# A change to a kernel

A Trainium2 kernel in raw Bass. Each change is traced through the code before it is run; then its result is given, and at the end why.

## The inputs

From the reference program:

~~~python
D_MODEL = 2048
BATCH = 1
SEQ = 256
DEPTH = 1
DEC_BATCH = 1
DEC_SEQ = 64
PAST_LEN = 256
CHUNK = 64
Q_BLOCK = 128
ATT_HEADS = 8
ATT_HD = 64
ATT_WIDTH = ATT_HEADS * 2 * ATT_HD
ROPE_DIM = ATT_HD // 4
ROPE_THETA = 500000.0
SSM_WIDTH = D_MODEL - ATT_WIDTH
SSM_P = 16
SSM_GROUPS = SSM_WIDTH // SSM_P
SSM_N = 64
DT_MIN = 0.001
DT_MAX = 0.1
IN_WIDTH = 3 * ATT_WIDTH + SSM_WIDTH
PEER_HEADS = 8
PEER_KEYS = 128
PEER_EXPERTS = PEER_KEYS * PEER_KEYS
PEER_QDIM = 256
PEER_HALF = PEER_QDIM // 2
PEER_TOPK = 16
PEER_BLOCK = 128
EPS = 1e-6
NEG_INF = -1e30
kernel_name = 'hymba_diffattn_s5_peer_stream_step'
~~~

The reference program's inputs, by name, type and shape:

~~~text
x_prompt: float32 [1, 256, 2048]
x_sample: float32 [1, 64, 2048]
cache_k: float32 [1, 1, 256, 8, 2, 64]
cache_v: float32 [1, 1, 256, 8, 128]
state_ssm_re: float32 [1, 1, 64, 64]
state_ssm_im: float32 [1, 1, 64, 64]
norm1_g: float32 [1, 2048]
w_in: float32 [1, 2048, 4096]
q_norm_g: float32 [1, 64]
k_norm_g: float32 [1, 64]
lambda_q1: float32 [1, 64]
lambda_k1: float32 [1, 64]
lambda_q2: float32 [1, 64]
lambda_k2: float32 [1, 64]
subln_g: float32 [1, 128]
ssm_a_re: float32 [1, 64, 64]
ssm_a_im: float32 [1, 64, 64]
ssm_log_dt: float32 [1, 64]
ssm_b_re: float32 [1, 64, 64, 16]
ssm_b_im: float32 [1, 64, 64, 16]
ssm_c_re: float32 [1, 64, 16, 64]
ssm_c_im: float32 [1, 64, 16, 64]
ssm_d: float32 [1, 1024]
w_glu: float32 [1, 1024, 1024]
b_glu: float32 [1, 1024]
w_out: float32 [1, 2048, 2048]
norm2_g: float32 [1, 2048]
w_peer_q: float32 [1, 2048, 2048]
peer_keys: float32 [1, 8, 2, 128, 128]
peer_u: float32 [1, 16384, 2048]
peer_v: float32 [1, 16384, 2048]
~~~

## The kernel

This version passes the check below. Parts that the changes do not touch are left out, as marked.

~~~python
import math
import numpy as np
import concourse.bass as bass
from concourse import mybir
from contextlib import ExitStack
F32 = mybir.dt.float32
F32R = mybir.dt.float32r
BF16 = mybir.dt.bfloat16
U32 = mybir.dt.uint32
I32 = mybir.dt.int32
ALU = mybir.AluOpType
ACT = mybir.ActivationFunctionType
AX = mybir.AxisListType
P = 128
D = 2048
T_PROMPT, T_SAMPLE = 256, 64
T = T_PROMPT + T_SAMPLE
TILES = [(0, 128), (128, 128), (256, 64)]
NT = len(TILES)
DC = D // P
COLS = 512
BLOCK = 2048
HEADS, HD = 8, 64
PAST = 256
SSM_P, GROUPS, SSM_N = 16, 64, 64
GP = GROUPS // 2
STEP = 8
CH_PROMPT, CH_SAMPLE = T_PROMPT // STEP, T_SAMPLE // STEP
CH = CH_PROMPT + CH_SAMPLE
SEG = CH_SAMPLE
SEGS = CH // SEG
PH, PK, TOPK = 8, 128, 16
HC = 2 * PH
EPS = 1e-6
LAM_INIT = 0.8 - 0.6 * math.exp(-0.3 * 0)
SLOTS = 4
SECS = [48, 48, 32]
SECTIONS = len(SECS)
SEC_AT = [sum(SECS[:s]) for s in range(SECTIONS)]
GI = 8
GCH = PK // GI
GT = 16
GTB = T // GT
LOW = -3.0e38
TWO_PI = (6.28125, 0.0019350051879882812, 3.0199159819e-07)
N_IN, N_GLU, N_OUT, N_PQ = 32, 4, 16, 16
B_IN, B_GLU = 0, N_IN
B_OUT = B_GLU + N_GLU
B_PQ = B_OUT + N_OUT
B_EXP = B_PQ + N_PQ
GATE_EXP = 23
GATE_FIRST, GATE_LAST = 25, 45
def gate_batches(block):
    blocks, total = GATE_LAST - GATE_FIRST + 1, T // 4
    return [m for m in range(total) if GATE_FIRST + m * blocks // total == block]
def build(nc, io):
    ctx = ExitStack()
    def sb(name, shape, dt=F32):
        return ctx.enter_context(nc.sbuf_tensor(name, shape, dt))
    def sem(name):
        return ctx.enter_context(nc.semaphore(name))
    with ctx:
        ARENA = 43590
# ... lines 64 to 66 left out
        with ExitStack() as front:
            arena = front.enter_context(nc.sbuf_tensor("arena", [P, ARENA], F32))
            small = front.enter_context(nc.sbuf_tensor("small", [P, 960], F32))
        with ExitStack() as front:
            xT = front.enter_context(nc.sbuf_tensor("xT", [P, DC, T], F32))[:, :, :]
        with ExitStack() as front:
            front.enter_context(nc.sbuf_tensor("arena_before_xn2T", [P, 12288], F32))
            xn2T = front.enter_context(nc.sbuf_tensor("xn2T", [P, DC, T], F32))[:, :, :]
# ... lines 75 to 78 left out
        psum = ctx.enter_context(nc.psum_tensor("psum", [P, 8, COLS], F32))
        used = [0]
        def stat(*dims):
            n = math.prod(dims)
            used[0] += n
            assert used[0] <= 960, used
            r = small[:, used[0] - n:used[0]]
            return r.rearrange("p (a b) -> p a b", a=dims[0]) if len(dims) == 2 else r
        def at(word, *dims):
            n = math.prod(dims)
            assert word + n <= ARENA, (word, dims)
            r = arena[:, word:word + n]
            if len(dims) == 2:
                return r.rearrange("p (a b) -> p a b", a=dims[0])
            if len(dims) == 3:
                return r.rearrange("p (a b c) -> p a b c", a=dims[0], b=dims[1])
            return r
        def spread(ap, *shape):
            return ap.broadcast_to(list(shape))
# ... lines 98 to 112 left out
        WX = [at(17408, GP, 128), at(21504, GP, 128)]
        tmp_big = at(0, GP, 128)
        bbar = [at(4096, 512), at(4608, 512)]
        PWR, PWI = at(14336, 9, GP), at(14624, 9, GP)
# ... lines 117 to 121 left out
        AJR, AJI = at(28160, 8, GP), at(28416, 8, GP)
        CA = [at(29696, GP, 128), at(25600, GP, 128)]
# ... lines 124 to 136 left out
        X = at(0, STEP * 1024)
        dprod = at(6464, GROUPS, SSM_P)
        Xg = at(14336, 2, 1024)
        UG = at(8192, GROUPS, CH)
        FS = at(14336, CH, 2 * GP)
        WTs = at(5440, 2, 512)
        HP = at(0, SEGS * (SEG + 1), 2 * GP).rearrange("p (s c) x -> p s c x", s=SEGS)
# ... lines 144 to 147 left out
        AR, AN = at(43040, SEG, 2 * GP), at(10752, SEG, 2 * GP)
        Y = at(17408, STEP * 1024)
# ... lines 150 to 156 left out
        sc = at(10240, NT, D)
        sc2 = at(16384, 4, PK)
        cand, cand2 = at(18432, PH, 256), at(16384, PH, 256)
        eq_k = at(18432, PH * TOPK, TOPK)
# ... lines 161 to 169 left out
        def ex(word, n, dt=F32):
            r = experts[:, word:word + n]
            return r if dt == F32 else r.bitcast(dt)
        H = ex(0, max(SECS) * T).rearrange("p (i t) -> p i t", i=max(SECS))
        gstream = [ex(15360 + GI * T * i, GI * T) for i in range(2)]
        acc = ex(20480, DC * T).rearrange("p (a b) -> p a b", a=DC)
        g_stage = [ex(20480 + GT * PK * i, GT * PK) for i in range(2)]
        oneB = [ex(24576 + 1024 * i, 1024).rearrange("p (t j) -> p t j", t=8) for i in range(2)]
        oneA = [ex(26624 + 1024 * i, 1024).rearrange("p (t j) -> p t j", t=8) for i in range(2)]
        gT, iT, jT = (ex(15360 + T * i, T) for i in range(3))
        x3 = ex(0, NT * D).rearrange("p (a b) -> p a b", a=NT)
        def a_block(s):
            return B_EXP + 2 * SEC_AT[s]
        def b_block(s, half):
            return a_block(s) + SECS[s] + half * SECS[s] // 2
        xd = x_parts[:, :, :, :].rearrange("p a d t -> p (a d t)").rearrange("p (d c) -> p d c", d=DC)
        LOW_AT = (384, 512, 320)
        def dense_part(p, j, n):
            t0 = LOW_AT[n] if p else TILES[n][0]
            return xd[:, 4 * j:4 * j + 4, t0:t0 + TILES[n][1]]
        def peer_part(p, j, n):
            t0, r = TILES[n]
            return x_parts[:, p, 4 * j:4 * j + 4, t0:t0 + r]
        fold = at(25600, COLS)
        def bank(b, n=COLS):
            return psum[:, b, 0:n]
        names = """consts x0 x1 x2 ssq var std xn tr1 xT x1_hi x1_lo mask ca dk
            slot0 slot1 slot2 slot3 in_mm in_out in_fold u_saved s5in
            lam_e lam s5dt s5exp s5sin s5w k7mm k7out k7st tz v_out k_out
            hvar hstd qk_ready qk_tr qkT  xg cache s_mm s_sm s_mx s_exp w_ready w_tr wT wT_part pv o_out
            ovar ostd o_ready xs ug_tr ug wt_tr wt f_mm f_out hp hc h_out y_mm y_gl y_save y_in0 y_in1
            yT_tr y_hi y_lo glu_mm glu_b glu_s s_ready mix_tr mix_hi mix_lo x_re out_mm out_x bg
            ssq2 var2 std2 xn2 tr2 xn2T keys x_hi qT sc_mm sc_out gmx gex picks pick_tr
            x_lo w_hi w_lo w_used iota_ps eqa one gs_mm gs_out gw0 gw1 gm0 gm1 h_g e_w g_lo g_hi e_o e_acc x_sv x_bk fin_tr fin y_out dve rec""".split()
        S = {n: sem(n) for n in names}
        class Chain:
            def __init__(self, eng, name):
                self.eng, self.sem, self.n = eng, S[name], 0
            def add(self, ins):
                self.n += 1
                ins.then_inc(self.sem, 1)
            def wait(self):
                self.eng.wait_ge(self.sem, self.n)
            def __call__(self, ins):
                self.add(ins)
                self.wait()
        block = ctx.enter_context(nc.Block())
        CONSTS = [(ident[:, :], io["ident"]), (g1, io["norm1_g"]), (g2, io["norm2_g"]),
                  (iota, io["iota"].partition_broadcast(P)), (rope, io["rope"]), (qk_g[:, 0, :], io["q_g"].partition_broadcast(P)),
                  (qk_g[:, 1, :], io["k_g"].partition_broadcast(P)), (sub_g, io["sub_g"].partition_broadcast(P)),
                  (h0[:, 0:GP], io["h0_re"]), (h0[:, GP:], io["h0_im"]), (dmask, io["dmask"]),
                  (skip, io["skip"])] + [
                      (lam_in[:, i, :], io[n].partition_broadcast(P)) for i, n in enumerate(("lq1", "lq2", "lk1", "lk2"))]
        S5IN = [(prm[:, 0, :], io["a_re"]), (prm[:, 1, :], io["a_im"]), (prm[:, 2, :], io["log_dt"])] + [
            (bcin[:, i, :], io[n]) for i, n in enumerate(("b_re", "b_im", "c_re", "c_im"))]
        ALL_CONSTS = 16 * len(CONSTS)
        @block.sync
        def _(sp):
            for n, (t0, r) in enumerate(TILES):
                sp.dma_start(x_tok[0:r, n, :], io["x"][t0:t0 + r, :]).then_inc(S[f"x{n}"], 16)
            def turn(source, first, base, i, free=True):
                for s in range(SLOTS):
                    src = io[source][bass.ds(i * SLOTS + (first + s), 1)].rearrange("o p n -> (o p) n")
                    if free:
                        sp.wait_ge(S["w_lo"], i * (4 * SLOTS) + 4 * (base + s - SLOTS + 1))
                    sp.dma_start(ring[:, s, :], src).then_inc(S[f"slot{s}"], 16)
            sp.wait_ge(S["x2"], 16)
# ... lines 237 to 284 left out
            for n, (t0, r) in enumerate(TILES):
                sp.dma_start(io["x_tmp"][t0:t0 + r, :], x2[0:r, n, :]).then_inc(S["x_sv"], 16)
            with sp.Fori(1, N_PQ // SLOTS) as i:
                turn("w_pq", 0, B_PQ, i)
            for s in range(SECTIONS):
                with sp.Fori(0, SECS[s] // SLOTS) as i:
                    turn("peer_u", SEC_AT[s], a_block(s), i)
                with sp.Fori(0, SECS[s] // SLOTS) as i:
                    turn("peer_v", SEC_AT[s], b_block(s, 0), i)
            sp.wait_ge(S["g_lo"], 2 * PK)
            sp.wait_ge(S["x_sv"], 16 * NT)
            for n, (t0, r) in enumerate(TILES):
                sp.dma_start(x3[0:r, n, :], io["x_tmp"][t0:t0 + r, :]).then_inc(S["x_bk"], 16)
            for n, (t0, r) in enumerate(TILES):
                sp.wait_ge(S["fin"], 4 * (n + 1))
                sp.dma_start(io["y"][t0:t0 + r, :], x3[0:r, n, :]).then_inc(S["y_out"], 16)
            sp.wait_ge(S["y_out"], 16 * NT)
        @block.gpsimd
        def _(pool):
# ... lines 304 to 306 left out
            def low_parts(first, end):
                with pool.Fori(first // SLOTS, end // SLOTS) as i:
                    for k in range(SLOTS):
                        for q in range(4):
                            pool.wait_ge(S["w_hi"], i * (4 * SLOTS) + (4 * k + q + 1))
                            pool.tensor_tensor(w_parts[:, q, 1, :], ring[:, k, 512 * q:512 * (q + 1)], w_parts[:, q, 0, :].bitcast(F32),
                                               ALU.subtract).then_inc(S["w_lo"], 1)
            low_parts(B_IN, B_IN + N_IN)
            pool.wait_ge(S["in_out"], 8 * NT)
# ... lines 316 to 318 left out
            def cols(ap):
                return ap.rearrange("p g (j n) -> p g j n", j=STEP)
            def steps(ap):
                return spread(ap.rearrange("p j g -> p g j").unsqueeze(3), *four)
            def chans(ap):
                return spread(ap.rearrange("p (g n) -> p g n", g=GP).unsqueeze(2), *four)
            rr, ri, cre, cim, ncim = steps(AJR), steps(AJI), chans(bcin[:, 2, :]), chans(bcin[:, 3, :]), chans(nci)
            pool.tensor_tensor(cols(CA[0]), rr, cre, ALU.mult).then_inc(S["ca"], 1)
# ... lines 327 to 351 left out
        def _(act):
# ... lines 353 to 361 left out
            def high_rows(j, part, ready, hi_s, src=None):
                for n, (t0, r) in enumerate(TILES):
                    m = NT * j + n
                    act.wait_ge(S[ready], m + 1)
                    rows = bank(4 + m % 4).rearrange("p (a b) -> p a b", a=4)[:, :, 0:r] if src is None else src[:, 4 * j:4 * j + 4, t0:t0 + r]
                    act.activation(part(0, j, n), rows, ACT.Copy).then_inc(S[hi_s], 1)
            def start_product(block, *rows):
                high_rows(0, *rows)
                high_rows(1, *rows)
                for b in range(1, 4):
                    high(0, block + b)
                    if b < 3:
                        high_rows(b + 1, *rows)
            def high(i, b, turn=SLOTS):
                k = b % SLOTS
                act.wait_ge(S[f"slot{k}"], i * (16 * turn // SLOTS) + 16 * (b // SLOTS + 1))
                for q in range(4):
                    if not (isinstance(i, int) and i == b == 0):
                        act.wait_ge(S["w_used"], i * (4 * turn) + (4 * b + q - 3))
                    act.activation(w_parts[:, q, 0, :], ring[:, k, 512 * q:512 * (q + 1)], ACT.Copy).then_inc(S["w_hi"], 1)
            high(0, B_IN)
            start_product(B_IN, dense_part, "xT", "x1_hi", xT)
# ... lines 384 to 392 left out
            def evac_in(i, c2):
                for n, (t0, r) in enumerate(TILES):
                    dst = proj[0:r, bass.ds(i, 1), n, c2 * COLS:(c2 + 1) * COLS].rearrange("p o n -> p (o n)")
                    act.wait_ge(S["in_mm"], i * (2 * NT) + (c2 * NT + n + 1))
                    act.activation(dst, psum[0:r, 3 * c2 + n, :] if n < 2 else psum[64:128, 3 * c2 + n, :], ACT.Copy).then_inc(S["in_out"], 1)
            for b in range(4, 8):
                high(0, b)
# ... lines 400 to 420 left out
            for n, (t0, r) in enumerate(TILES):
                for j in range(4):
                    act.wait_ge(S["qk_tr"], 4 * n + j + 1)
                    act.activation(qkT[:, 4 * j:4 * j + 4, t0:t0 + r],
                                   bank((4 * n + j) % 8).rearrange("p (a b) -> p a b", a=4)[:, :, 0:r], ACT.Copy).then_inc(S["qkT"], 1)
            keys_of = [128, 256, 320]
            def products_out(parity):
                act.wait_ge(S["k7mm"], parity + 1)
                act.activation(k7.rearrange("p (g c n) -> p c g n", c=2, n=SSM_P)[:, parity],
                               bank(5).rearrange("p (g n) -> p g n", g=GP), ACT.Copy).then_inc(S["k7out"], 1)
            def weights_T(u):
                n, h = divmod(u, HEADS)
                r, kk = TILES[n][1], keys_of[n]
                act.wait_ge(S["w_tr"], u + 1)
                if u >= 2:
                    act.wait_ge(S["pv"], u - 1)
                full = kk // P
                src = bank(4).rearrange("p (a b) -> p a b", a=4)
                act.activation(wT[:, u % 2, 0:full, 0:r], src[:, 0:full, 0:r], ACT.Copy).then_inc(S["wT"], 1)
                if kk % P:
                    act.activation(wT[0:64, u % 2, full, 0:r], src[0:64, full, 0:r], ACT.Copy).then_inc(S["wT_part"], 1)
            for u in range(NT * HEADS):
                n, h = divmod(u, HEADS)
# ... lines 444 to 455 left out
            for k in range(8):
                act.wait_ge(S["ug_tr"], k + 1)
                act.activation(UG[:, 8 * k:8 * k + 8, :], bank(k, 320).rearrange("p (a b) -> p a b", a=8), ACT.Copy).then_inc(S["ug"], 1)
            for q in range(16):
                act.wait_ge(S["wt_tr"], q + 1)
                if q >= 2:
                    act.wait_ge(S["f_mm"], q - 1)
                act.activation(WTs[:, q % 2, :], bank(6 + q % 2), ACT.Copy).then_inc(S["wt"], 1)
                if q in (2, 5, 8):
                    n, r = q // 3, TILES[q // 3][1]
# ... lines 466 to 499 left out
            def queries_out(c):
                act.wait_ge(S["w_used"], 4 * B_PQ + 16 * (c + 1))
                for k in range(4):
                    act.activation(qT[:, 4 * c + k, :], bank(4 * (c % 2) + k, T), ACT.Copy).then_inc(S["qT"], 1)
            def scores_out(c):
                for n, (t0, r) in enumerate(TILES):
                    act.wait_ge(S["sc_mm"], NT * c + n + 1)
                    act.activation(sc[0:r, n, COLS * c:COLS * (c + 1)], psum[0:r, 4 * (c % 2) + n, :], ACT.Copy).then_inc(S["sc_out"], 1)
            for b in range(4, N_PQ):
                high(0, B_PQ + b)
                if b % 4 == 0:
                    queries_out(b // 4 - 1)
                if b > 4 and b % 4 == 1:
                    scores_out(b // 4 - 1)
            high(0, a_block(0))
            queries_out(3)
            def gelu(s, i, k):
                act.wait_ge(S["w_used"], i * 16 + 4 * (a_block(s) + k + 1))
                act.activation(H[:, bass.ds(i * 4 + k, 1), :].rearrange("p o t -> p (o t)"), bank(k % 2, T),
                               ACT.Gelu_apprx_tanh).then_inc(S["h_g"], 1)
            def gates_out(m):
                tb, part = divmod(m, GT // 4)
                if part == 0 and tb >= 2:
                    act.wait_ge(S[f"gw{tb % 2}"], 16 * (tb // 2))
                act.wait_ge(S["gs_mm"], m + 1)
                stage = g_stage[tb % 2].rearrange("p (i t) -> p i t", t=GT)[:, :, 4 * part:4 * part + 4]
                act.activation(stage, bank(2 + m % 3).rearrange("p (t i) -> p i t", t=4), ACT.Copy).then_inc(S["gs_out"], 1)
                if part == GT // 4 - 1:
                    act.wait_ge(S["gs_out"], m + 1)
                    act.dma_start(io["g_tmp"][:, :, tb, :].rearrange("c p x -> p c x"),
                                  g_stage[tb % 2].rearrange("p (c x) -> p c x", c=GCH)).then_inc(S[f"gw{tb % 2}"], 16)
            def gates_in(c):
                if c >= 2:
                    act.wait_ge(S["e_w"], GI * (c - 1))
                act.dma_start(gstream[c % 2], io["g_tmp"][c].rearrange("p b x -> p (b x)")).then_inc(S[f"gm{c % 2}"], 16)
            act.wait_ge(S["x_sv"], 16 * NT)
            for s in range(SECTIONS):
                a, b0, n = a_block(s), b_block(s, 0), SECS[s]
                if s:
                    act.wait_ge(S["e_w"], SEC_AT[s])
                    act.wait_ge(S["g_lo"], 2 * SEC_AT[s])
                    high(0, a + 1)
                    gelu(s, 0, 0)
                    for k in range(2, SLOTS):
                        high(0, a + k)
                        gelu(s, 0, k - 1)
                    with act.Fori(1, n // SLOTS) as i:
                        for k in range(SLOTS):
                            high(i, a + k)
                            gelu(s, i + (-1 if k == 0 else 0), (k - 1) % SLOTS)
                    high(0, b0)
                    gelu(s, n // SLOTS - 1, SLOTS - 1)
                else:
                    for b in range(n):
                        high(0, a + b + 1)
                        gelu(0, 0, b)
                        if b == 0:
                            scores_out(3)
                        if b == GATE_EXP:
                            for t in range(NT):
                                r = TILES[t][1]
                                act.wait_ge(S["gmx"], t + 1)
                                act.activation(gate[0:r, t, :], gate[0:r, t, :], ACT.Exp).then_inc(S["gex"], 1)
                        for m in gate_batches(b):
                            gates_out(m)
                    act.wait_ge(S["gw0"], 16 * (GTB // 2))
                    act.wait_ge(S["gw1"], 16 * (GTB // 2))
                    gates_in(0)
                    gates_in(1)
                for k in range(n // 2):
                    if k:
                        high(0, b0 + k)
                    c = SEC_AT[s] // GI + k // 4
                    if k % 4 == 1 and 1 <= c < GCH - 1:
                        gates_in(c + 1)
                with act.Fori(n // 8, n // 4) as i:
                    for k in range(SLOTS):
                        high(i, b0 + k)
                if s + 1 < SECTIONS:
                    high(0, a_block(s + 1))
        @block.vector
        def _(dve):
            chain = Chain(dve, "dve")
            def tt(out, a, b, op):
                return dve.tensor_tensor(out, a, b, op)
            def var_of(dst, src, n):
                return dve.tensor_scalar(dst, src, 1.0 / n, EPS, ALU.mult, ALU.add)
            def norm_rows(src, dst, ssq_s, var_s, std_s, xn_s):
                for n, (t0, r) in enumerate(TILES):
                    dve.wait_ge(S[ssq_s], n + 1)
                    var_of(var[0:r, n:n + 1], ssq[0:r, n:n + 1], D).then_inc(S[var_s], 1)
                for n, (t0, r) in enumerate(TILES):
                    dve.wait_ge(S[std_s], n + 1)
                    chain(dve.reciprocal(rstd[0:r, n:n + 1], var[0:r, n:n + 1]))
                    dve.tensor_scalar(dst[0:r, n, :], src[0:r, n, :], rstd[0:r, n:n + 1], None, ALU.mult).then_inc(S[xn_s], 1)
            def folded(b):
                chain(dve.tensor_copy(fold[0:64, :], psum[64:128, b, :]))
                chain(tt(fold[0:64, :], psum[0:64, b, :], fold[0:64, :], ALU.add))
                return fold[0:64, :]
            def gain_out(j, dst, gain, tr_s, out_s):
                for n, (t0, r) in enumerate(TILES):
                    m = NT * j + n
                    dve.wait_ge(S[tr_s], m + 1)
                    tt(dst[:, 4 * j:4 * j + 4, t0:t0 + r], bank(4 + m % 4).rearrange("p (a b) -> p a b", a=4)[:, :, 0:r],
                       spread(gain[:, 4 * j:4 * j + 4].unsqueeze(2), P, 4, r), ALU.mult).then_inc(S[out_s], 1)
            def low_rows(j, parts, hi_s, lo_s, src=None):
                for n, (t0, r) in enumerate(TILES):
                    m = NT * j + n
                    rows = (bank(4 + m % 4).rearrange("p (a b) -> p a b", a=4)[:, :, 0:r] if src is None
                            else src[:, 4 * j:4 * j + 4, t0:t0 + r])
                    dve.wait_ge(S[hi_s], m + 1)
                    tt(parts(1, j, n), rows, parts(0, j, n).bitcast(F32), ALU.subtract).then_inc(S[lo_s], 1)
            def rows_out(dst, gain, tr_s, out_s, parts, hi_s, lo_s):
                for j in range(5):
                    if j < 4:
                        gain_out(j, dst, gain, tr_s, out_s)
                    if j:
                        low_rows(j - 1, parts, hi_s, lo_s, dst)
# ... lines 618 to 659 left out
            def times(outr, outi, ar, ai, br, bi, tmp):
                chain(tt(outr, ar, br, ALU.mult))
                chain(tt(tmp, ai, bi, ALU.mult))
                chain(tt(outr, outr, tmp, ALU.subtract))
                chain(tt(outi, ar, bi, ALU.mult))
                chain(tt(tmp, ai, br, ALU.mult))
                chain(tt(outi, outi, tmp, ALU.add))
# ... lines 667 to 674 left out
            def per_channel(ap):
                return spread(ap.unsqueeze(2), P, GP, SSM_P)
            def grp(ap):
                return ap.rearrange("p (g n) -> p g n", g=GP)
            times(grp(bbar[0]), grp(bbar[1]), per_channel(cr), per_channel(ci), grp(bcin[:, 0, :]), grp(bcin[:, 1, :]),
                  grp(tmp_big.rearrange("p a b -> p (a b)")[:, 0:512]))
            def fold_in(c):
                kind, c2 = divmod(c, 2)
                dst = proj[0:64, kind, 2, c2 * COLS:(c2 + 1) * COLS]
                dve.wait_ge(S["in_out"], NT * (c + 1))
                tt(dst, psum[0:64, 3 * c2 + 2, :], dst, ALU.add).then_inc(S["in_fold"], 1)
            four = (P, GP, STEP, SSM_P)
            def cols(ap):
                return ap.rearrange("p g (j n) -> p g j n", j=STEP)
            def steps(ap):
                return spread(ap.rearrange("p j g -> p g j").unsqueeze(3), *four)
            def chans(ap):
                return spread(grp(ap).unsqueeze(2), *four)
            qr, qi, br, bi = steps(PWR[:, 1:9, :]), steps(PWI[:, 1:9, :]), chans(bbar[0]), chans(bbar[1])
            for w, x, y, op in ((WX[0], br, bi, ALU.subtract), (WX[1], bi, br, ALU.add)):
# ... lines 695 to 715 left out
                def per_head(ap):
                    return spread(ap[0:r, :].rearrange("p (k h) -> p k h", k=2).unsqueeze(3), *heads)
# ... lines 718 to 737 left out
            def head_out(u):
                n, h = divmod(u, HEADS)
                r = TILES[n][1]
                dve.wait_ge(S["pv"], u + 1)
                dve.tensor_copy(o_tok[0:r, n, 128 * h:128 * h + 128], psum[0:r, 6 + u % 2, 0:128]).then_inc(S["o_out"], 1)
# ... lines 743 to 794 left out
            for n, (t0, r) in enumerate(TILES):
# ... lines 796 to 802 left out
                chain(dve.tensor_scalar(hr[0:r, 0:HEADS], hr[0:r, 0:HEADS], 1.0 - LAM_INIT, None, ALU.mult))
                chain(tt(o, o, spread(hr[0:r, 0:HEADS].unsqueeze(2), r, HEADS, 2 * HD), ALU.mult))
                tt(o, o, spread(sub_g[0:r].unsqueeze(1), r, HEADS, 2 * HD), ALU.mult).then_inc(S["o_ready"], 1)
            dve.wait_ge(S["f_mm"], 16)
            for ri in range(2):
# ... lines 808 to 814 left out
            with dve.Fori(0, SEG) as i:
                def slot(k):
                    return HP[:, :, bass.ds(i + k, 1), :].rearrange("p s o x -> p s (o x)")
                old = slot(0)
                add = FS.rearrange("p (s c) x -> p s c x", s=SEGS)[:, :, bass.ds(i, 1), :].rearrange("p s o x -> p s (o x)")
                tt(t1, old, spread(a8r.unsqueeze(1), P, SEGS, 2 * GP), ALU.mult).then_inc(S["rec"], 1)
                tt(t2[:, :, 0:GP], old[:, :, GP:], spread(a8n[:, 0:GP].unsqueeze(1), P, SEGS, GP), ALU.mult).then_inc(S["rec"], 1)
                tt(t2[:, :, GP:], old[:, :, 0:GP], spread(a8n[:, GP:].unsqueeze(1), P, SEGS, GP), ALU.mult).then_inc(S["rec"], 1)
                dve.wait_ge(S["rec"], i * 5 + 3)
                tt(t1, t1, t2, ALU.add).then_inc(S["rec"], 1)
                dve.wait_ge(S["rec"], i * 5 + 4)
                tt(slot(1), t1, add, ALU.add).then_inc(S["rec"], 1)
                dve.wait_ge(S["rec"], i * 5 + 5)
            dve.wait_ge(S["rec"], 5 * SEG)
            def carried(new, add, old, ar, an, u1, u2):
                chain.add(tt(u1, old, ar, ALU.mult))
                chain.add(tt(u2[..., 0:GP], old[..., GP:], an[..., 0:GP], ALU.mult))
                chain(tt(u2[..., GP:], old[..., 0:GP], an[..., GP:], ALU.mult))
                chain(tt(u1, u1, u2, ALU.add))
                chain(tt(new, u1, add, ALU.add))
# ... lines 835 to 840 left out
            carried(HP[:, 1:4, 1:SEG, :], HP[:, 1:4, 1:SEG, :], spread(HP[:, 1:4, 0:1, :], *inner),
                    spread(AR[:, 0:SEG - 1, :].unsqueeze(1), *inner), spread(AN[:, 0:SEG - 1, :].unsqueeze(1), *inner), far1, far2)
            dve.tensor_copy(HCt.rearrange("p x (s c) -> p x s c", s=SEGS),
                            HP[:, :, 0:SEG, :].rearrange("p s c x -> p x s c")).then_inc(S["hc"], 1)
# ... lines 845 to 871 left out
            norm_rows(x2, xn2, "ssq2", "var2", "std2", "xn2")
            rows_out(xn2T, g2, "tr2", "xn2T", peer_part, "x_hi", "x_lo")
            def top16(rows, values, value_of, index_of, rest_of, count):
                for k in range(count):
# ... lines 876 to 887 left out
            for c in range(4):
                for n, (t0, r) in enumerate(TILES):
                    dve.wait_ge(S["sc_out"], NT * c + n + 1)
                    at_c = slice(HC * n + 4 * c, HC * n + 4 * c + 4)
                    top16(r, lambda k: sc[0:r, n, PK * (4 * c + k):PK * (4 * c + k + 1)], lambda k: sv[0:r, HC * n + 4 * c + k, :],
                          lambda k: si[0:r, k, :], lambda k: sc2[0:r, k, :], 4)
                    chain(dve.tensor_copy(sif[0:r, at_c], si[0:r]))
            for n, (t0, r) in enumerate(TILES):
                four = (r, PH, TOPK, TOPK)
                s4 = sv[0:r, HC * n:HC * (n + 1)].rearrange("p (h c) k -> p h c k", c=2)
                f4 = sif[0:r, HC * n:HC * (n + 1)].rearrange("p (h c) k -> p h c k", c=2)
                chain(tt(cand[0:r].rearrange("p h (a b) -> p h a b", a=TOPK), spread(s4[:, :, 0, :].unsqueeze(3), *four),
                         spread(s4[:, :, 1, :].unsqueeze(2), *four), ALU.add))
                top16(r, lambda k: cand[0:r, k, :], lambda k: fv[0:r, k, :], lambda k: fp[0:r, k, :],
                      lambda k: cand2[0:r, k, :], PH)
                tt(gate[0:r, n, :].rearrange("p (h k) -> p h k", h=PH), fv[0:r], spread(fv[0:r, :, 0:1], r, PH, TOPK),
                   ALU.subtract).then_inc(S["gmx"], 1)
                fpu = fp[0:r].rearrange("p h k -> p (h k)")
                chain(dve.tensor_scalar(pa_u[0:r], fpu, 4, None, ALU.logical_shift_right))
                chain(dve.tensor_scalar(pb_u[0:r], fpu, 15, None, ALU.bitwise_and))
                for c, (pu, pf, pick) in enumerate(((pa_u, pa, pick_i), (pb_u, pb, pick_j))):
                    flat = pf[0:r].rearrange("p h k -> p (h k)")
                    chain(dve.tensor_copy(flat, pu[0:r]))
                    chain(tt(eq_k[0:r], spread(iota[0:r, 0:TOPK].unsqueeze(1), r, PH * TOPK, TOPK),
                             spread(flat.unsqueeze(2), r, PH * TOPK, TOPK), ALU.is_equal))
                    e4 = eq_k[0:r].rearrange("p (h k) a -> p h k a", h=PH)
                    chain(tt(e4, e4, spread(f4[:, :, c, :].unsqueeze(2), *four), ALU.mult))
                    chain(dve.tensor_reduce(pick[0:r, n, :], eq_k[0:r], AX.X, ALU.add))
            for n, (t0, r) in enumerate(TILES):
                dve.wait_ge(S["gex"], n + 1)
                g3 = gate[0:r, n, :].rearrange("p (h k) -> p h k", h=PH)
                chain(dve.tensor_reduce(gs[0:r], g3, AX.X, ALU.add))
                chain(dve.reciprocal(gs[0:r], gs[0:r]))
                tt(g3, g3, spread(gs[0:r].unsqueeze(2), r, PH, TOPK), ALU.mult).then_inc(S["picks"], 1)
                dve.wait_ge(S["picks"], n + 1)
            dve.tensor_copy(psum[:, 7, 0:PK], iota).then_inc(S["iota_ps"], 1)
            dve.wait_ge(S["pick_tr"], NT)
            for n, (t0, r) in enumerate(TILES):
                for k, dst in enumerate((gT, iT, jT)):
                    chain.add(dve.tensor_copy(dst[:, t0:t0 + r], psum[:, 4 + n, 128 * k:128 * k + r]))
            chain.wait()
            dve.wait_ge(S["iota_ps"], 1)
            all_keys = spread(psum[:, 7, 0:PK].unsqueeze(1), P, 8, PK)
            eqA = psum[:, 5:7, :].rearrange("p b (t j) -> p (b t) j", t=4)
            for e in range(T // 8):
                eight = slice(8 * e, 8 * e + 8)
                jj, ii, gg = (spread(w[:, eight].unsqueeze(2), P, 8, PK) for w in (jT, iT, gT))
                if e >= 2:
                    dve.wait_ge(S["gs_mm"], 2 * (e - 1))
                if e:
                    dve.wait_ge(S["one"], 2 * e)
                tt(eqA, all_keys, ii, ALU.is_equal).then_inc(S["eqa"], 1)
                tt(oneB[e % 2], all_keys, jj, ALU.is_equal).then_inc(S["one"], 1)
                dve.wait_ge(S["eqa"], e + 1)
                tt(oneA[e % 2], eqA, gg, ALU.mult).then_inc(S["one"], 1)
            def h_split(h, done, k, used):
                hi, lo = h_parts[:, k % 2, 0, :], h_parts[:, k % 2, 1, :]
                if used is not None:
                    dve.wait_ge(S["w_used"], used)
                dve.tensor_scalar(hi, h, 1.0, None, ALU.mult).then_inc(S["g_hi"], 1)
                dve.wait_ge(S["g_hi"], done)
                tt(lo, h, hi.bitcast(F32), ALU.subtract).then_inc(S["g_lo"], 1)
            def weighted(s, k):
                g = SEC_AT[s] + k
                c = g // GI
                h = H[:, k, :]
                if g % GI == 0:
                    dve.wait_ge(S[f"gm{c % 2}"], 16 * (c // 2 + 1))
                dve.wait_ge(S["h_g"], g + 1)
                gate_k = gstream[c % 2].rearrange("p (b i t) -> p b i t", i=GI, t=GT)[:, :, g % GI, :]
                tt(h.rearrange("p (b t) -> p b t", t=GT), h.rearrange("p (b t) -> p b t", t=GT), gate_k, ALU.mult).then_inc(S["e_w"], 1)
                dve.wait_ge(S["e_w"], g + 1)
                h_split(h, 2 * SEC_AT[s] + k + 1, k, 4 * b_block(s, 0) + 2 * (k - 1) if k >= 2 else None)
            def again(s, i, k):
                h = H[:, bass.ds(i * 8 + k, 1), :].rearrange("p o t -> p (o t)")
                h_split(h, i * 8 + (2 * SEC_AT[s] + SECS[s] + k + 1), k, i * 16 + (4 * b_block(s, 1) + 2 * (k - 1)))
            for s in range(SECTIONS):
                for k in range(SECS[s]):
                    weighted(s, k)
                again(s, 0, 0)
                for half in range(2):
                    for k in range(8):
                        if k % 4 == 3:
                            dve.wait_ge(S["w_used"], 4 * b_block(s, half) + 2 * SECS[s] - 1 + k // 4)
                        else:
                            dve.wait_ge(S["e_o"], 6 * (2 * s + half) + k - k // 4 + 1)
                        a = acc[:, 8 * half + k, :]
                        if s == 0:
                            dve.tensor_copy(a, bank((k + 2) % 8, T)).then_inc(S["e_acc"], 1)
                        else:
                            tt(a, bank((k + 2) % 8, T), a, ALU.add).then_inc(S["e_acc"], 1)
                    if half == 0:
                        for k in range(1, 8):
                            again(s, 0, k)
                        with dve.Fori(1, SECS[s] // 8) as i:
                            for k in range(8):
                                again(s, i, k)
            dve.wait_ge(S["x_bk"], 16 * NT)
            for n, (t0, r) in enumerate(TILES):
                for j in range(4):
                    dve.wait_ge(S["fin_tr"], 4 * n + j + 1)
                    xx = x3[0:r, n, COLS * j:COLS * (j + 1)]
                    tt(xx, psum[0:r, (4 * n + j) % 8, :], xx, ALU.add).then_inc(S["fin"], 1)
        @block.tensor
        def _(pe):
            def transposes(src_of, ready, tr, out, quads):
                for n, (t0, r) in enumerate(TILES):
                    pe.wait_ge(S[ready], n + 1)
                    for j in range(quads):
                        m = quads * n + j
                        if m >= 8:
                            pe.wait_ge(S[out], m - 7)
                        for k in range(4):
                            ins = pe.transpose(psum[:, m % 8, 128 * k:128 * k + r], src_of(n, r, 4 * j + k), ident[0:r, 0:r])
                        ins.then_inc(S[tr], 1)
            def rows_T(j, src_of, ready, tr, out):
                for n, (t0, r) in enumerate(TILES):
                    m = NT * j + n
                    if ready:
                        pe.wait_ge(S[ready], n + 1)
                    if m >= 4:
                        pe.wait_ge(S[out], m - 3)
                    for k in range(4):
                        ins = pe.transpose(psum[:, 4 + m % 4, 128 * k:128 * k + r], src_of(n, r, 4 * j + k), ident[0:r, 0:r])
                    ins.then_inc(S[tr], 1)
            def rows_ahead(b, lo_s, *rows):
                if b == 0:
                    rows_T(0, *rows)
                if b < 3:
                    rows_T(b + 1, *rows)
                pe.wait_ge(S[lo_s], NT * (b + 1))
            def dense(i, g0, per_chunk, chunks, mm, out, first=False, ahead=None, fold_s=None):
                for c in range(chunks):
                    for dc in range(4 * per_chunk):
                        q = dc % 4
                        if ahead and c == q == 0:
                            ahead(dc // 4)
                        pe.wait_ge(S["w_lo"], i * (4 * chunks * per_chunk) + (4 * (g0 + c * per_chunk) + dc + 1))
                        for n, (t0, r) in enumerate(TILES):
                            if dc == 0 and not (first and c < 2):
                                pe.wait_ge(S[out], i * (NT * chunks) + (NT * (c - 2) + n + 1))
                                if fold_s and n == 2:
                                    pe.wait_ge(S[fold_s], i * chunks + (c - 1))
                            start, stop = dc == 0, dc == 4 * per_chunk - 1
# ... lines 1032 to 1043 left out
                        if not stop:
                            ins.then_inc(S["w_used"], 1)
                        else:
                            pe.wait_ge(S[mm], i * (NT * chunks) + NT * (c + 1))
                            pe.sem_inc(S["w_used"], 1)
            pe.wait_ge(S["consts"], ALL_CONSTS)
            dense(0, B_IN, 4, 2, "in_mm", "in_out", first=True, ahead=lambda b: rows_ahead(
# ... lines 1051 to 1074 left out
            def key_blocks(n):
                return [min(P, keys_of[n] - a) for a in range(0, keys_of[n], P)]
            def weights_T(u):
                n, r, b = u // HEADS, TILES[u // HEADS][1], u % 2
                pe.wait_ge(S["w_ready"], u + 1)
                if u:
                    pe.wait_ge(S["wT"], u)
                if u > 2 * HEADS:
                    pe.wait_ge(S["wT_part"], u - 2 * HEADS)
                for k, w in enumerate(key_blocks(n)):
                    ins = pe.transpose(psum[0:w, 4, 128 * k:128 * k + r], sm[u % 3][0:r, 0, 128 * k:128 * k + w], ident[0:r, 0:r])
                ins.then_inc(S["w_tr"], 1)
# ... lines 1087 to 1102 left out
            def s5_products(u):
                parity, part = divmod(u, units // 2)
                pr = slice(64 * parity, 64 * parity + 64)
                if u == units // 2:
                    pe.wait_ge(S["k7out"], 1)
                for gp in range(3 * part, min(3 * part + 3, GP)):
                    out = psum[:, 5, 16 * gp:16 * gp + 16]
                    pe.matmul(out, WX[0][pr, gp, :], bcin[pr, 2, 16 * gp:16 * gp + 16], start=True, stop=False)
                    ins = pe.matmul(out, WX[1][pr, gp, :], nci[pr, 16 * gp:16 * gp + 16], start=False, stop=True)
                    if gp == GP - 1:
                        ins.then_inc(S["k7mm"], 1)
# ... lines 1114 to 1133 left out
            def state_matrices(q):
                if q >= 2:
                    pe.wait_ge(S["wt"], q - 1)
                for k in range(4):
                    ins = pe.transpose(psum[:, 6 + q % 2, 128 * k:128 * k + 128], WX[k % 2][:, 2 * q + k // 2, :], ident[:, :])
                ins.then_inc(S["wt_tr"], 1)
            def state_inputs(q):
                pe.wait_ge(S["wt"], q + 1)
                for k in range(8):
                    gp, ri, par = 2 * q + k // 4, (k // 2) % 2, k % 2
                    ins = pe.matmul(psum[64 * par:64 * par + 64, 3 * ri + gp // 12, CH * (gp % 12):CH * (gp % 12) + CH],
                                    WTs[:, q % 2, 128 * (2 * (k // 4) + ri) + 64 * par:128 * (2 * (k // 4) + ri) + 64 * par + 64],
                                    UG[:, 2 * gp + par, :], start=True, stop=True)
                ins.then_inc(S["f_mm"], 1)
# ... lines 1148 to 1155 left out
            def own_inputs(q, k):
                g = 8 * (q // 2) + 2 * k + q % 2
                pe.matmul(psum[0:CH, q % 8, 128 * k:128 * k + 128], UG[:, g, :], Tg[:, :, g, :], start=k == 0, stop=False)
# ... lines 1159 to 1176 left out
            def y_ahead(b):
                pe.wait_ge(S[f"y_in{b}"], 16 * NT)
                rows_T(b, lambda n, r, dc: y_tok[0:r, n, 128 * dc:128 * (dc + 1)], None, "yT_tr", "y_lo")
                pe.wait_ge(S["y_lo"], NT * (b + 1))
# ... lines 1181 to 1187 left out
            def product(out, q, column, moving, start, stop):
                c = slice(column, column + 128)
                pe.matmul(out, w_parts[:, q, 0, c], moving(0), start=start, stop=False)
                pe.matmul(out, w_parts[:, q, 0, c], moving(1), start=False, stop=False)
                return pe.matmul(out, w_parts[:, q, 1, c], moving(0), start=False, stop=stop)
            def key_scores(c):
                pe.wait_ge(S["qT"], 4 * (c + 1))
                for n, (t0, r) in enumerate(TILES):
                    for j in range(4):
                        hc = 4 * c + j
                        ins = pe.matmul(psum[0:r, 4 * (c % 2) + n, 128 * j:128 * j + 128], qT[:, hc, t0:t0 + r],
                                        keys[:, 128 * hc:128 * (hc + 1)], start=True, stop=True)
                    ins.then_inc(S["sc_mm"], 1)
            pe.wait_ge(S["keys"], 16)
            for c in range(4):
                for b in range(4):
                    if c == 0:
                        rows_ahead(b, "x_lo", lambda n, r, dc: xn2[0:r, n, 128 * dc:128 * (dc + 1)], "xn2", "tr2", "xn2T")
                    if c and b == 1:
                        key_scores(c - 1)
                    for q in range(4):
                        pe.wait_ge(S["w_lo"], 4 * B_PQ + 16 * c + 4 * b + q + 1)
                        for k in range(4):
                            if c >= 2 and b == q == k == 0:
                                pe.wait_ge(S["sc_out"], NT * (c - 1))
                            ins = product(psum[:, 4 * (c % 2) + k, 0:T], q, 128 * k, lambda p: x_parts[:, p, 4 * b + q, :],
                                          b == q == 0, b == q == 3)
                        ins.then_inc(S["w_used"], 1)
            pe.wait_ge(S["sc_out"], 3 * NT)
            def spread_gates(m):
                pe.wait_ge(S["one"], 2 * (m // 2 + 1))
                if m >= 3:
                    pe.wait_ge(S["gs_out"], m - 2)
                for t in range(4):
                    k = 4 * (m % 2) + t
                    ins = pe.matmul(psum[:, 2 + m % 3, PK * t:PK * (t + 1)], oneB[m // 2 % 2][:, k, :], oneA[m // 2 % 2][:, k, :],
                                    start=True, stop=True)
                ins.then_inc(S["gs_mm"], 1)
            for s in range(SECTIONS):
                n = SECS[s]
                def block_in(i, b, free=True):
                    if free:
                        pe.wait_ge(S["h_g"], i * 4 + (SEC_AT[s] + b - 1))
                    for q in range(4):
                        pe.wait_ge(S["w_lo"], i * 16 + (4 * (a_block(s) + b) + q + 1))
                        for d in range(4):
                            dc = 4 * q + d
                            ins = product(bank(b % 2, T), q, 128 * d, lambda p: x_parts[:, p, dc, :], dc == 0, dc == DC - 1)
                        ins.then_inc(S["w_used"], 1)
                if s == 0:
                    for b in range(n):
                        block_in(0, b, b >= 2)
                        if b == 0:
                            key_scores(3)
                        if b == GATE_EXP + 1:
                            for t in range(NT):
                                r = TILES[t][1]
                                pe.wait_ge(S["picks"], t + 1)
                                for k, src in enumerate((gate, pick_i, pick_j)):
                                    ins = pe.transpose(psum[:, 4 + t, 128 * k:128 * k + r], src[0:r, t, :], ident[0:r, 0:r])
                                ins.then_inc(S["pick_tr"], 1)
                        for m in gate_batches(b):
                            spread_gates(m)
                    pe.wait_ge(S["gs_out"], 4 * GTB)
                else:
                    pe.wait_ge(S["e_acc"], 16 * s)
                    with pe.Fori(0, n // SLOTS) as i:
                        for b in range(SLOTS):
                            block_in(i, b)
                for half in range(2):
                    def experts_out(i, first=False, last=False):
                        for k in range(SLOTS):
                            for q in range(4):
                                ii = q // 2
                                if q % 2 == 0:
                                    pe.wait_ge(S["g_lo"], i * 8 + (2 * SEC_AT[s] + n * half + 2 * k + ii + 1))
                                pe.wait_ge(S["w_lo"], i * 16 + (4 * (b_block(s, half) + k) + q + 1))
                                start, stop = first and k == ii == 0, last and k == 3 and ii == 1
                                for d in range(4):
                                    dd = 4 * (q % 2) + d
                                    if start and half == 0 and dd >= 6:
                                        pe.wait_ge(S["h_g"], SEC_AT[s] + n - (7 - dd))
                                    if start and half:
                                        pe.wait_ge(S["e_acc"], 16 * s + dd + 1)
                                    ins = product(bank((dd + 2) % 8, T), q, 128 * d, lambda p: h_parts[:, ii, p, :], start, stop)
                                    if stop and d < 3:
                                        ins.then_inc(S["e_o"], 1)
                                ins.then_inc(S["w_used"], 1)
                    experts_out(0, first=True)
                    with pe.Fori(1, n // 8 - 1) as i:
                        experts_out(i)
                    experts_out(n // 8 - 1, last=True)
            for n, (t0, r) in enumerate(TILES):
                for j in range(4):
                    m = 4 * n + j
                    if m == 0:
                        pe.wait_ge(S["e_acc"], 16 * SECTIONS)
                    if m >= 8:
                        pe.wait_ge(S["fin"], m - 7)
                    for k in range(4):
                        ins = pe.transpose(psum[0:r, m % 8, 128 * k:128 * k + 128], acc[:, 4 * j + k, t0:t0 + r], ident[:, :])
                    ins.then_inc(S["fin_tr"], 1)
def stream(w, order=None):
    rows, columns = w.shape
    b = w.reshape(rows // COLS, 4, P, columns // COLS, COLS).transpose(3, 0, 2, 1, 4)
    if order is not None:
        b = b[order]
    return np.ascontiguousarray(b.reshape(-1, P, BLOCK))
def states(a):
    a = a.reshape(GP, 2, SSM_N, *a.shape[2:])
    return np.ascontiguousarray(np.moveaxis(a, 0, 2).reshape(P, GP, *a.shape[3:]).reshape(P, -1))
def kernel(**inputs):
# ... lines 1300 to 1316 left out
    skip = np.concatenate([np.zeros((P - SSM_P, GROUPS), np.float32), a["ssm_d"][0].reshape(GROUPS, SSM_P).T])
    u = a["peer_u"][0].reshape(PK, P, DC, P)
    v = a["peer_v"][0].reshape(PK // 2, 2, P, 2, 1024)
    v = [v[SEC_AT[s] // 2:(SEC_AT[s] + SECS[s]) // 2].transpose(3, 0, 2, 1, 4).reshape(SECS[s], P, BLOCK) for s in range(SECTIONS)]
    arrays = {
# ... lines 1322 to 1336 left out
        "w_glu": stream(a["w_glu"][0]), "w_out": stream(a["w_out"][0]), "w_pq": stream(a["w_peer_q"][0]),
        "peer_u": u.transpose(0, 3, 2, 1).reshape(PK, P, BLOCK),
        "peer_v": np.concatenate(v),
    }
    arrays = {k: np.ascontiguousarray(v) for k, v in arrays.items()}
    nc = bacc.Bacc("TRN2", target_bir_lowering=False, num_devices=1)
    io = {k: nc.dram_tensor(f"in_{k}", v.shape, F32, kind="ExternalInput").ap() for k, v in arrays.items()}
    outs = {"y": (T, D), "k_all": (T, 1024), "v_all": (T, 1024), "states": (P, 2, 2 * GP)}
    for k, shape in outs.items():
        io[k] = nc.dram_tensor(f"out_{k}", shape, F32, kind="ExternalOutput").ap()
    for k, n in (("u_tmp", 1024), ("y_tmp", 1024), ("x_tmp", D)):
        io[k] = nc.dram_tensor(k, (T, n), F32, kind="Internal").ap()
    io["g_tmp"] = nc.dram_tensor("g_tmp", (GCH, P, GTB, GI * GT), F32, kind="Internal").ap()
# ... lines 1350 to 1357 left out
~~~

## The check

Each version is built for the chip and then run in the instruction-level simulator with its race detector on. The run must end, and the outputs must be finite and agree with the reference within bounds. A version can fail by a data race, a semaphore race, a deadlock, NaN or inf, wrong values, a read of memory that it has not written, or a refusal by the build. The simulator fills memory that was never written with NaN and refuses most reads of bytes that still belong to an earlier tile. The race detector takes semaphore waits and drains, with what follows from them, as order. Queue order serves between TensorE's matmuls and transposes, except in the row-tile case below; on another engine it does not order a compute instruction's write after an earlier compute instruction's read, whatever the distance. It also counts as data races, when nothing orders them, two engines on one PSUM bank and 32-partition quadrant, reads included; two matmuls from different row tiles of one tiling mode into one bank and quadrant; and two Pool instructions in which different Q7 cores both read or both write the same 16 partitions, the cores being counted from each operand's start partition. A wait on an engine's compute instruction covers its earlier compute instructions. Most reads of SBUF or PSUM bytes last written under another tensor's name are refused, padding included.

## Change 1, to the kernel above

~~~diff
--- before.py
+++ after.py
@@ -200,7 +200,7 @@
             ovar ostd o_ready xs ug_tr ug wt_tr wt f_mm f_out hp hc h_out y_mm y_gl y_save y_in0 y_in1
             yT_tr y_hi y_lo glu_mm glu_b glu_s s_ready mix_tr mix_hi mix_lo x_re out_mm out_x bg
             ssq2 var2 std2 xn2 tr2 xn2T keys x_hi qT sc_mm sc_out gmx gex picks pick_tr
-            x_lo w_hi w_lo w_used iota_ps eqa one gs_mm gs_out gw0 gw1 gm0 gm1 h_g e_w g_lo g_hi e_o e_acc x_sv x_bk fin_tr fin y_out dve rec""".split()
+            x_lo w_hi w_lo w_used iota_ps eqa one g_scaled gs_mm gs_out gw0 gw1 gm0 gm1 h_g e_w g_lo g_hi e_o e_acc x_sv x_bk fin_tr fin y_out dve rec""".split()
         S = {n: sem(n) for n in names}
         class Chain:
             def __init__(self, eng, name):
@@ -528,6 +528,10 @@
                     act.wait_ge(S["gs_out"], m + 1)
                     act.dma_start(io["g_tmp"][:, :, tb, :].rearrange("c p x -> p c x"),
                                   g_stage[tb % 2].rearrange("p (c x) -> p c x", c=GCH)).then_inc(S[f"gw{tb % 2}"], 16)
+            def gates_on(e):
+                act.wait_ge(S["eqa"], e + 1)
+                for t in range(8):
+                    act.activation(oneA[e % 2][:, t, :], oneA[e % 2][:, t, :], ACT.Copy, scale=gT[:, 8 * e + t:8 * e + t + 1]).then_inc(S["g_scaled"], 1)
             def gates_in(c):
                 if c >= 2:
                     act.wait_ge(S["e_w"], GI * (c - 1))
@@ -560,7 +564,11 @@
                                 r = TILES[t][1]
                                 act.wait_ge(S["gmx"], t + 1)
                                 act.activation(gate[0:r, t, :], gate[0:r, t, :], ACT.Exp).then_inc(S["gex"], 1)
+                        if b == GATE_FIRST - 1:
+                            gates_on(0)
                         for m in gate_batches(b):
+                            if m % 2 == 0 and m + 2 < T // 4:
+                                gates_on(m // 2 + 1)
                             gates_out(m)
                     act.wait_ge(S["gw0"], 16 * (GTB // 2))
                     act.wait_ge(S["gw1"], 16 * (GTB // 2))
@@ -928,18 +936,13 @@
             chain.wait()
             dve.wait_ge(S["iota_ps"], 1)
             all_keys = spread(psum[:, 7, 0:PK].unsqueeze(1), P, 8, PK)
-            eqA = psum[:, 5:7, :].rearrange("p b (t j) -> p (b t) j", t=4)
             for e in range(T // 8):
                 eight = slice(8 * e, 8 * e + 8)
-                jj, ii, gg = (spread(w[:, eight].unsqueeze(2), P, 8, PK) for w in (jT, iT, gT))
+                jj, ii = (spread(w[:, eight].unsqueeze(2), P, 8, PK) for w in (jT, iT))
                 if e >= 2:
                     dve.wait_ge(S["gs_mm"], 2 * (e - 1))
-                if e:
-                    dve.wait_ge(S["one"], 2 * e)
-                tt(eqA, all_keys, ii, ALU.is_equal).then_inc(S["eqa"], 1)
+                tt(oneA[e % 2], all_keys, ii, ALU.is_equal).then_inc(S["eqa"], 1)
                 tt(oneB[e % 2], all_keys, jj, ALU.is_equal).then_inc(S["one"], 1)
-                dve.wait_ge(S["eqa"], e + 1)
-                tt(oneA[e % 2], eqA, gg, ALU.mult).then_inc(S["one"], 1)
             def h_split(h, done, k, used):
                 hi, lo = h_parts[:, k % 2, 0, :], h_parts[:, k % 2, 1, :]
                 if used is not None:
@@ -1215,7 +1218,8 @@
                         ins.then_inc(S["w_used"], 1)
             pe.wait_ge(S["sc_out"], 3 * NT)
             def spread_gates(m):
-                pe.wait_ge(S["one"], 2 * (m // 2 + 1))
+                pe.wait_ge(S["one"], m // 2 + 1)
+                pe.wait_ge(S["g_scaled"], 4 * (m + 1))
                 if m >= 3:
                     pe.wait_ge(S["gs_out"], m - 2)
                 for t in range(4):
~~~

### Trace

1. The hunks, in order.
- `names`: adds semaphore `g_scaled`.
- ScalarE: adds `gates_on(e)`, which waits `eqa >= e+1`. It then runs eight in-place `Copy` activations on `oneA[e % 2][:, t, :]` with `scale=gT[:, 8e+t]`, each adding 1 to `g_scaled`.
- ScalarE loop: `gates_on(0)` at b == 24; `gates_on(m // 2 + 1)` before `gates_out(m)` for even m with m+2 < 80.
- VectorE: drops `eqA` (PSUM banks 5, 6), the gate multiply and the waits `one >= 2e` and `eqa >= e+1`. The key compare now writes `oneA` directly and increments `eqa`; `one` rises once per e.
- TensorE: `spread_gates(m)` waits `one >= m//2+1` and `g_scaled >= 4(m+1)`.

2. Semaphore count. The printed names come to 127 with the new one, against 256 on the core. There is room.

3. Operands. `scale` is a [P,1] fp32 column of `gT`, which comes from `ex(...)` with default F32. The Trainium skill (ScalarE: Activation LUTs) says an activation computes func(scale*in+bias), with scale an immediate or a per-partition pointer. Input and output are [128,128] fp32 in SBUF. The VectorE compare has one PSUM input (`all_keys`, bank 7), one SBUF input and an SBUF output, the same form as the `oneB` line. Values are 0*g or 1*g, so the product is as before.

4. Does `gT` hold data when ScalarE reads it? VectorE writes it under `chain.add(dve.tensor_copy(dst[:, t0:t0 + r], ...))` for all three tiles, calls `chain.wait()`, and only then issues the compare that raises `eqa`. ScalarE waits `eqa >= 1`. All 320 columns are written; the last read is 8*39+7 = 319.

5. Are the eight scalings complete before TensorE reads them? For m = 2e, `k = 4*(m % 2)+t` gives 0..3 and the wait is 8e+4, so the first four activations of step e. For m = 2e+1, k is 4..7 and the wait is 8e+8. At m=0: 4; m=41 (e=20): 168; m=79: 320. Total increments are 40*8 = 320. Only ScalarE raises `g_scaled`, with e ascending, so other increments cannot satisfy the wait.

6. Is `oneB` covered by the new count? `one` is e+1 after step e, and TensorE waits m//2+1 = e+1. The `eqa` compare precedes it on VectorE and is covered too.

7. Reuse of the buffers. At e=2 VectorE waits `gs_mm >= 2`, so m=0 and 1 have finished. Matmul 1 waited `g_scaled >= 8`, so all ScalarE reads and writes of `oneA[0]` are behind it. At e=20 the wait is 38, covering m=36,37 (step 18), which needed `g_scaled` 152 = 8*19. At e=39 it is 76, covering step 37. For e=0 and 1 there is no previous user of this loop. The earlier users of the experts area are partly left out. The first write to `oneA` now comes just after `chain.wait()`, `pick_tr` and `iota_ps`, about one compare earlier; the old `oneB[0]` write sat behind the same waits. Printed lines show no other access to words 26624 to 28671 in this period: `acc` ends at 25600, `g_stage` at 24576.

8. The removed waits. `one >= 2e` guarded the previous step's read of `eqA` against the next write of it. `eqa >= e+1` guarded the read of `eqA` after its write. Both concern a buffer that is gone. Two compares in a row now write different buffers and only read bank 7, `iT` and `jT`.

9. PSUM. VectorE now reads bank 7 only. TensorE writes banks 2, 3, 4 here and 0, 1 in `block_in`. Could m=2 in bank 4 meet VectorE's copy from bank 4 in the picks? It waits `one >= 2`, which lies after those copies. Could the expert products reach bank 7 while compares still read it? TensorE first waits `gs_out >= 80`, which rests on `gs_mm` 80 and so on `one` 40. `gates_on` touches no PSUM.

10. Deadlock at the start. ScalarE at b=24 has issued `high(0, a+25)` and `gelu(0,0,24)`, then waits `eqa >= 1`. VectorE needs `pick_tr` 3; TensorE raises it after `block_in(0,24)` once `picks` arrives. `picks` needs `gex`, issued by ScalarE at b=23. TensorE's batches for block 24 are none. The chain closes without needing anything later on ScalarE.

11. Deadlock in steady state. Block 25 takes m = 0..3 (21m < 80).
- m=0: `gates_on(1)` needs `eqa` 2, and e=1 has no `gs_mm` wait. `gates_out(0)` then needs `gs_mm` 1, met with `g_scaled` 4.
- m=2: `gates_on(2)` needs e=2, hence `gs_mm` 2. TensorE's m=1 needs only `g_scaled` 8 and `one` 1, both met.
- General even m: step m/2+1 needs `gs_mm >= m`, thus matmul group m-1. That needs `g_scaled` 4m, supplied by step m/2-1, and `gs_out >= m-3`, supplied earlier by ScalarE.

Across a block edge, m=4 in block 26: TensorE needs `g_scaled` 20 and 24 are already given; its group 3 needs `gs_out` 1. `block_in(0,26)` uses a weight block whose `high` ran at b=25's start.

12. The end. m=76 (21*76//80 = 19, block 44) runs `gates_on(39)`, as 78 < 80. m=78 skips. Block 45 takes 77, 78, 79. Steps 0..39 each run once.

13. Does the DMA into `gstream[0]` overwrite `gT` too early? Both begin at word 15360. The last reader is now ScalarE at step 39. Before `gates_in(0)` ScalarE has run `act.wait_ge(S["gs_out"], m + 1)` with m=79, a wait on its own later activation, which covers the earlier ones. It also waits `gw0` and `gw1` at 160. The `iT` and `jT` reads lie behind `one` 40, `gs_mm` 80 and that same wait.

14. Weighing. No fault is found. The riskiest new access is the in-place ScalarE write of `oneA[e % 2]` against VectorE's rewrite two steps later; it is closed by `pe.wait_ge(S["g_scaled"], 4 * (m + 1))` together with `dve.wait_ge(S["gs_mm"], 2 * (e - 1))`. What stays open is the unseen earlier use of the experts words and builder handling of a pointer scale with `Copy`. The forecast is a pass.

Verdict before the run: it passes the check (chance of passing: 89 in 100).

### Result

The version passed the check. It also gave the right result on a Trainium2 chip.

## Why change 1 passed

A near version deadlocked:

~~~text
DeadlockException: Deadlock detected!
simulate(): machine quiescent with 46 timeline(s) still parked — deadlock:
  core 0 I-12589: parked on SemWait { wait: SyncWait { sync_type: semaphore, id: 209, ant_name: Some("gs_out"), wait_mode: sem_ge_imm, wait_value: Some(1), wait_reg: None }, receive_overhead_ns: 29 }
  core 0 I-19185: parked on SemWait { wait: SyncWait { sync_type: semaphore, id: 202, ant_name: Some("w_lo"), wait_mode: sem_ge_reg, wait_value: None, wait_reg: Some("SP_tmp_356") }, receive_overhead_ns: 0 }
[cut]
~~~

From that version to this one:

~~~diff
--- before.py
+++ after.py
@@ -565,8 +565,9 @@
                                 act.wait_ge(S["gmx"], t + 1)
                                 act.activation(gate[0:r, t, :], gate[0:r, t, :], ACT.Exp).then_inc(S["gex"], 1)
-                        for m in gate_batches(b + 1):
-                            if m % 2 == 0:
-                                gates_on(m // 2)
+                        if b == GATE_FIRST - 1:
+                            gates_on(0)
                         for m in gate_batches(b):
+                            if m % 2 == 0 and m + 2 < T // 4:
+                                gates_on(m // 2 + 1)
                             gates_out(m)
                     act.wait_ge(S["gw0"], 16 * (GTB // 2))
~~~

The easiest place to break was ScalarE's lead over itself. Scaling step e waits `eqa >= e+1`. VectorE writes that step only after `gs_mm >= 2*(e-1)`, and TensorE's group m waits `gs_out >= m-2` from m = 3 on.

In this version `gates_on(m // 2 + 1)` stands directly before `gates_out(m)`. Its step needs `gs_mm >= m`, so groups up to m-1, whose strictest wait is `gs_out >= m-3`. ScalarE has already supplied that. For m = 4, step 3 needs group 3, hence `gs_out` 1, and `gates_out(0)` has run.

The near version looped over `gate_batches(b + 1)` first. At b = 24 it ran steps 0 and 1. At b = 25 the next batches are m = 4 to 7, so it ran steps 2 and 3 before `gates_out(0)`. Step 3 needs `gs_mm` 4 and so group 3, which waits `gs_out >= 1`; that increment stood behind step 3 on ScalarE.

The message shows exactly a `gs_out` wait of value 1. That line names no engine, but only m = 3 in `spread_gates` gives that value. The parked `w_lo` wait is likely a ring refill stalled behind it. The rule is in the code's waits: ScalarE runs its queue in order, so an increment behind a blocked wait never comes.

The trace in hindsight. The forecast was right. Step 11 decided it: its general form, `gs_mm >= m` against `gs_out >= m-3`, is the inequality that the near version broke, and its case m = 4 is the very step.

Step 7 is false in one detail: "about one compare earlier". Formerly the `eqA` compare and the `oneB` compare both came before the first `oneA` write, so it moved two compares earlier; the conclusion stands on the shared waits.

The 127 names, 320 increments, 168, 152, 38, 76 and 160 recount correctly. Step 7 also rested partly on left-out earlier users of the experts words, and step 14 left open the builder's handling of a pointer scale with `Copy`. The pass and the right result on the chip settle both for this kernel.

To carry over. When a stage moved to another engine is issued ahead of that engine's own evacuation of a small PSUM ring, compute how far the lead reaches and check that every group it needs waits only for evacuations already issued, including at the first block edge.
